# A change to a kernel

A Trainium2 kernel in raw Bass. Each change is traced through the code before it is run; then its result is given, and at the end why.

## The inputs

From the reference program:

~~~python
D_MODEL = 2048
BATCH = 1
SEQ = 512
DEPTH = 2
N_MIXERS = 2
N_ATTN_LAYERS = (DEPTH + 1) // 2
N_LRU_LAYERS = DEPTH // 2
HEAD_DIM = 64
N_HEADS = D_MODEL // HEAD_DIM
N_KV_HEADS = N_HEADS // 8
GROUP = N_HEADS // N_KV_HEADS
WINDOW = 128
BLOCK = 128
Q_W = N_HEADS * HEAD_DIM
KV_W = N_KV_HEADS * HEAD_DIM
ATTN_IN_W = Q_W + 2 * KV_W + Q_W
LRU_W = D_MODEL
LRU_BLOCK_W = 256
N_LRU_BLOCKS = LRU_W // LRU_BLOCK_W
CONV_W = 4
C_RG = 8.0
LRU_IN_W = 2 * LRU_W
NORM_EPS = 1e-6
MASK_VALUE = -1e30
kernel_name = "hybrid_swa_sink_rglru_interleaved"
_drawn_inputs = setup_inputs
def setup_inputs(seed: int = 0) -> dict:
    key = jax.random.key(seed)
    ks = jax.random.split(key, 16)
    f32 = jnp.float32
    nrm = lambda k, shape, fan_in: jax.random.normal(k, shape, f32) * (fan_in ** -0.5)
    x = jax.random.normal(ks[0], (BATCH, SEQ, D_MODEL), f32)
    norm_pre = 1.0 + 0.05 * jax.random.normal(ks[1], (DEPTH, D_MODEL), f32)
    norm_post = 1.0 + 0.05 * jax.random.normal(ks[2], (DEPTH, D_MODEL), f32)
    attn_w_in = nrm(ks[3], (N_ATTN_LAYERS, D_MODEL, ATTN_IN_W), D_MODEL)
    attn_w_out = nrm(ks[4], (N_ATTN_LAYERS, Q_W, D_MODEL), Q_W)
    attn_sinks = 0.5 * jax.random.normal(ks[5], (N_ATTN_LAYERS, N_HEADS), f32)
    lru_w_in = nrm(ks[6], (N_LRU_LAYERS, D_MODEL, LRU_IN_W), D_MODEL)
    lru_conv_w = nrm(ks[7], (N_LRU_LAYERS, CONV_W, LRU_W), CONV_W)
    lru_conv_b = 0.01 * jax.random.normal(ks[8], (N_LRU_LAYERS, LRU_W), f32)
    lru_w_a = nrm(ks[9], (N_LRU_LAYERS, N_LRU_BLOCKS, LRU_BLOCK_W, LRU_BLOCK_W), LRU_BLOCK_W)
    lru_b_a = 0.01 * jax.random.normal(ks[10], (N_LRU_LAYERS, N_LRU_BLOCKS, LRU_BLOCK_W), f32)
    lru_w_x = nrm(ks[11], (N_LRU_LAYERS, N_LRU_BLOCKS, LRU_BLOCK_W, LRU_BLOCK_W), LRU_BLOCK_W)
    lru_b_x = 0.01 * jax.random.normal(ks[12], (N_LRU_LAYERS, N_LRU_BLOCKS, LRU_BLOCK_W), f32)
    u = jax.random.uniform(ks[13], (N_LRU_LAYERS, LRU_W), f32, 0.9, 0.999)
    a0 = u ** (1.0 / C_RG)
    lru_lambda = jnp.log(a0) - jnp.log1p(-a0)
    lru_w_out = nrm(ks[14], (N_LRU_LAYERS, LRU_W, D_MODEL), LRU_W)
    return {
        "x": x, "norm_pre": norm_pre, "norm_post": norm_post,
        "attn_w_in": attn_w_in, "attn_w_out": attn_w_out, "attn_sinks": attn_sinks,
        "lru_w_in": lru_w_in, "lru_conv_w": lru_conv_w, "lru_conv_b": lru_conv_b,
        "lru_w_a": lru_w_a, "lru_b_a": lru_b_a, "lru_w_x": lru_w_x, "lru_b_x": lru_b_x,
        "lru_lambda": lru_lambda, "lru_w_out": lru_w_out,
    }
def setup_inputs(seed=0):
    import zlib
    import numpy as np
    out = dict(_drawn_inputs(seed))
    spreads = {}
    factors = {'attn_sinks': 3.428, 'lru_b_a': 50.218, 'lru_b_x': 24.845}
    for name, (base, spread) in spreads.items():
        noise = np.random.default_rng([zlib.crc32(name.encode()), seed]).standard_normal(out[name].shape)
        drawn = base * np.exp(spread * noise) if base else spread * noise
        out[name] = __import__('jax').numpy.asarray(drawn.astype(out[name].dtype))
    for name, factor in factors.items():
        out[name] = (out[name] * factor).astype(out[name].dtype)
    return out
~~~

## The kernel

This version passes the check below. Parts that the changes do not touch are left out, as marked.

~~~python
from contextlib import ExitStack
import concourse.bass as bass
from concourse import mybir
F32 = mybir.dt.float32
F32R = mybir.dt.float32r
ALU = mybir.AluOpType
ACT = mybir.ActivationFunctionType
AX_X = mybir.AxisListType.X
ds = bass.ds
P = 128
SEQ = 512
D = 2048
KT = D // P
ST = SEQ // P
HEAD = 64
# ... lines 16 to 18 left out
CHUNKS = D // 256
# ... lines 20 to 24 left out
DEPTH = 4
LRU_DEPTH = 3
U_V, U_K, U_Q = 0, 4, 8
U_ATT = 12
U_O1 = U_ATT + 8 * CHUNKS - 4
U_LRU = U_O1 + 40
U_O2 = U_LRU + 9 * CHUNKS
UNITS = U_O2 + 40
# ... lines 33 to 38 stand in the diff
def t_index(c, b, k):
    return 7 * c + (0 if b == 0 else 2 * b - 1 + k)
# ... lines 41 to 49 stand in the diff
        if slot(v) == slot(u):
            n += 16
            if U_LRU <= v < U_O2 and (v - U_LRU) % 9 == 8:
                n += 16
    return n
def build(nc, x, norm_pre, norm_post, w_in, w_out, sinks, l_in, conv_w, conv_b, w_a, b_a, w_x, b_x,
          lam, l_out, out):
    ctx = ExitStack()
    with ctx:
        base = (nc.sbuf_base + 63) // 64 * 64
        cursor = [base]
        def place(name, shape, dt, at=None):
# ... lines 62 to 64 left out
            if at is None:
                at = cursor[0]
                cursor[0] += (size + 31) // 32 * 32
            return nc.alloc_sbuf_tensor_at(name, shape, dt, offset=at)
        def sem(name):
            return ctx.enter_context(nc.semaphore(name))
        u_hi = place("u_hi", [P, KT, SEQ], F32R)
        u_lo = place("u_lo", [P, KT, SEQ], F32R)
# ... lines 73 to 84 left out
        eps = place("eps", [P, 1], F32)
        stat = place("stat", [P, 128], F32)
# ... lines 87 to 96 left out
        K = 1024
        gain_pre = place("gain_pre", [P, D], F32, y_at)
        un = place("un", [P, 2, D], F32, y_at + 8 * K)
# ... lines 100 to 127 left out
        bank = [ctx.enter_context(nc.psum_tensor(f"bank{i}", [P, 512], F32)) for i in range(8)]
        x_landed = [sem(f"x_landed{i}") for i in range(ST)]
        small_landed = sem("small_landed")
        row_landed = sem("row_landed")
        gain_spread = sem("gain_spread")
        gain_kept = sem("gain_kept")
# ... lines 134 to 136 left out
        raw_landed = [sem(f"raw_landed{i}") for i in range(DEPTH)]
        hi_done = sem("hi_done")
        lo_done = sem("lo_done")
        weights_used = sem("weights_used")
        consts_ready = sem("consts_ready")
# ... lines 142 to 145 left out
        sq_done = sem("sq_done")
        root_done = sem("root_done")
        sum_done = sem("sum_done")
        rstd_done = sem("rstd_done")
        scaled_done = sem("scaled_done")
        hg_done = sem("hg_done")
        h_ready = sem("h_ready")
        un_ready = sem("un_ready")
        u_turned = sem("u_turned")
        u_hi_done = sem("u_hi_done")
        u_lo_done = sem("u_lo_done")
# ... lines 157 to 164 left out
        gate_ready = sem("gate_ready")
# ... lines 166 to 190 left out
        xb_proj = sem("xb_proj")
# ... lines 192 to 211 left out
        LAM, B_A, B_X, CONV_B, CONV_W = 0, 16, 32, 48, 64
# ... lines 213 to 218 left out
        def _(sp):
            def load(s, u, free_after, src, parts=1):
                if free_after is not None:
                    sp.wait_ge(lo_done, free_after)
                dst = raw[:, s, :].rearrange("p (k n) -> p k n", n=src[0].shape[2])
                at = 0
                for part in src:
                    k = part.shape[1]
                    sp.dma_start(dst[:, at:at + k, :], part).then_inc(raw_landed[s], 16)
# ... lines 228 to 245 left out
            for v, r0, n in rows:
                sp.dma_start(vec_rows[r0:r0 + n * KT, :], v).then_inc(small_landed, 16)
# ... lines 248 to 288 left out
            for st in range(ST):
                for half in range(2):
                    sp.wait_ge(h_ready, 4 * (ST + st) + 2 * half + 2)
                    cols = slice(half * D // 2, (half + 1) * D // 2)
                    sp.dma_start(out[st * P:(st + 1) * P, cols], h[:, st, cols]).then_inc(stored, 16)
            sp.wait_ge(stored, 32 * ST)
        @block.gpsimd
        def _(pool):
            nc.gpsimd.memset(ones_row[:], 1.0).then_inc(consts_ready, 1)
            nc.gpsimd.memset(ident[:], 0.0).then_inc(consts_ready, 1)
            nc.gpsimd.memset(mask[:], 0.0).then_inc(consts_ready, 1)
            nc.gpsimd.memset(eps[:], EPS).then_inc(consts_ready, 1)
            pool.wait_ge(consts_ready, 4)
            nc.gpsimd.affine_select(out=ident[:], in_=ident[:], compare_op=ALU.not_equal, fill=1.0, base=0,
                                    pattern=[[-1, P]], channel_multiplier=1).then_inc(consts_ready, 1)
            nc.gpsimd.affine_select(out=mask[:], in_=mask[:], compare_op=ALU.is_ge, fill=MASKED, base=-1,
                                    pattern=[[1, 2 * P]], channel_multiplier=-1).then_inc(consts_ready, 1)
            pool.wait_ge(consts_ready, 6)
            nc.gpsimd.affine_select(out=mask[:], in_=mask[:], compare_op=ALU.is_ge, fill=MASKED, base=P,
                                    pattern=[[-1, 2 * P]], channel_multiplier=1).then_inc(consts_ready, 1)
            nc.gpsimd.memset(stat[:, 127:128], 0.0).then_inc(mix_ready, 1)
            nc.gpsimd.memset(stat[:, 125:126], 0.0).then_inc(ix_done, 1)
            def gate_mix(c):
                pool.wait_ge(pv_read, 4 * c + 4)
                pool.wait_ge(gate_ready, c + 2)
# ... lines 314 to 323 left out
            pool.dma_start(gain_pre[:], norm_pre[1:2, :].to_broadcast([P, D])).then_inc(pre2_landed, 16)
            pool.wait_ge(pre2_landed, 16)
            for st in range(ST):
                if st >= 2:
                    pool.wait_ge(u_turned, 4 * (ST + st - 1))
                for j in range(4):
                    cols = slice(512 * j, 512 * j + 512)
                    pool.wait_ge(h_ready, 4 * st + j + 1)
                    nc.gpsimd.tensor_tensor(un[:, st % 2, cols], h[:, st, cols], gain_pre[:, cols], ALU.mult)\
                        .then_inc(hg_done, 1)
                if st < 2:
                    pool.dma_start(x_again[st][:], x[(st + 2) * P:(st + 3) * P, :]).then_inc(again_landed[st], 16)
            def lru_product(j):
                pool.wait_ge(i_done, j + 1)
                nc.gpsimd.tensor_tensor(ig[:], ig[:], xc[:], ALU.mult).then_inc(ix_done, 1)
# ... lines 339 to 344 left out
        def _(act):
            def split_hi(s, u, landed_at, used):
                act.wait_ge(raw_landed[s], landed_at)
                if used is not None:
                    act.wait_ge(weights_used, used)
# ... lines 350 to 381 stand in the diff
            for t in range(2):
                for half in range(2):
                    nc.scalar.activation(kc[64 * half:64 * half + 64, 2 * t + 1, :],
                                         bank[4 + t][64:128, :], ACT.Copy).then_inc(k_kept, 1)
            def kg_build(c, group):
                act.wait_ge(k_kept, 8)
                nc.scalar.activation(kg_hi[:], kc[:, group, :], ACT.Copy).then_inc(kg_hi_done, 1)
            def v_build(c, group):
                act.wait_ge(v_kept, 4)
                nc.scalar.activation(v_both[:, :, 0:HEAD], vc[:, :, ds(group * HEAD, HEAD)], ACT.Copy)\
                    .then_inc(v_hi_done, 1)
            def q_kept(c):
                for t in range(2):
                    if t == 0:
                        act.wait_ge(q_proj, c + 1)
                    else:
                        act.wait_ge(weights_used, U_Q + 4 + 8 * c)
                    for odd in range(2):
                        rows = slice(HEAD * odd, HEAD * odd + HEAD)
                        nc.scalar.activation(q_both[rows, 2 * t + odd, :], bank[t][rows, :], ACT.Copy,
                                             scale=HEAD ** -0.5).then_inc(q_hi_done, 1)
# ... lines 403 to 420 left out
            def att_slot(c, s):
                for step in ATT_STEPS.get(s, ()):
                    if step[0] == "T":
# ... lines 424 to 427 left out
                        nc.scalar.activation(pt_hi[:, k, :], bank[6][:], ACT.Copy).then_inc(pt_hi_done, 1)
                    elif step[0] == "V":
                        act.wait_ge(pv_done, 4 * c + step[1] + 1)
                        nc.scalar.activation(pv_low[:], bank[7][HEAD:P, :], ACT.Copy).then_inc(pv_low_kept, 1)
# ... lines 432 to 434 left out
            def mix_split(layer, w):
                act.wait_ge(lmix_ready if layer else mix_ready, w + (1 if layer else 2))
                act.wait_ge(weights_used, (U_O2 - 1 if layer else U_O1) - 3 + w // 2)
                nc.scalar.activation(u_hi[:, 2 * w:2 * w + 2, :], mix[:, 2 * w:2 * w + 2, :], ACT.Copy)\
                    .then_inc(mix_hi, 1)
            def att_body(c, last):
                for s in range(8 if last else 16):
# ... lines 442 to 451 left out
                    if s == 8 or (last and s == 7):
                        act.wait_ge(mix_ready, c + 1)
                        for t in range(2):
                            if t == 0:
                                act.wait_ge(gate_proj, c + 1)
                            else:
                                act.wait_ge(weights_used, U_ATT + 4 + 8 * c)
# ... lines 459 to 469 left out
            def squares(layer, st, n):
                u0 = U_O2 if layer else U_O1
                if isinstance(n, int) and n == 3:
                    if st % 2:
                        act.wait_ge(weights_used, u0 + 24 + 8 * (st // 2) + 8)
                    else:
                        act.wait_ge(o_done, 11 * layer + 10 + st // 2)
                elif st == ST - 1:
                    act.wait_ge(weights_used, u0 + 8 * n + 8)
                else:
                    act.wait_ge(o_done, 11 * layer + 3 * n + st + 1)
                nc.scalar.activation(dump[:], bank[st][:], ACT.Square,
                                     accum_out=stat[:, ds(8 + 4 * st + n, 1)]).then_inc(o_squared, 1)
                act.wait_ge(o_squared, 16 * layer + 4 * n + st + 1)
            def root(kind, st):
                n = root_count(kind, st)
# ... lines 486 to 491 stand in the diff
                    nc.scalar.activation(dump[:], h[:, st, 512 * j:512 * j + 512], ACT.Square,
# ... lines 493 to 499 stand in the diff
                    if p == 5:
                        mix_split(layer, 7)
                    split(u0 + p + 3)
                with act.Fori(1, 3) as n:
                    for p in range(8):
                        if p == 0:
                            for st in range(ST):
                                squares(layer, st, n - 1)
                        u = u0 + 8 * n + p + 3
                        s = (u0 + p + 3) % DEPTH
                        split_hi(s, u, 32 * n + landed(u0 + 8 + p + 3) - 32, u - DEPTH + 1)
                for half in range(2):
                    for p in range(8):
                        u = u0 + 24 + 8 * half + p + 3
                        if half == 0 and p == 0:
                            for st in range(ST):
                                squares(layer, st, 2)
                        if half == 1 and p == 0:
                            squares(layer, 0, 3)
                            squares(layer, 1, 3)
                        if u < (U_LRU + 3 if layer == 0 else UNITS):
                            split(u)
                        if half == 1 and p in (0, 3):
                            st = p // 3
# ... lines 524 to 548 stand in the diff
                        split(U_LRU + 4 + 9 * j + p + 2)
                        return
                    u = U_LRU + 4 + 9 * j + p + 2
                    s = (4 + p + 2) % LRU_DEPTH
                    k0 = landed(U_LRU + 4 + p + 2)
                    per = landed(U_LRU + 13 + p + 2) - k0
                    split_hi(s, u, k0 + per * j, u - LRU_DEPTH + 1)
# ... lines 556 to 559 left out
                for t in range(2):
                    if t == 0:
                        act.wait_ge(xb_proj, j + 1)
                    else:
                        act.wait_ge(weights_used, U_LRU + 4 + 9 * j)
                    nc.scalar.activation(xc[:, t, :], bank[t][:], ACT.Identity, bias=column(CONV_B, t),
                                         scale=column(CONV_W + 3 * KT, t)).then_inc(conv_begun, 1)
                next_split(0)
                act.wait_ge(conv_tap, 6 * j + 6)
                nc.scalar.activation(xc_hi[:], xc[:], ACT.Copy).then_inc(xc_hi_done, 1)
# ... lines 570 to 572 left out
                for t in range(2):
                    if t == 0 and not last:
                        act.wait_ge(lgate_proj, j + 1)
                    else:
                        act.wait_ge(weights_used, U_LRU + 8 + 9 * j)
# ... lines 578 to 583 left out
                for t in range(2):
                    act.wait_ge(ri_proj, 3 * j + t + 1)
                    nc.scalar.activation(rg[:, t, :], bank[4 + t][:], ACT.Sigmoid, bias=column(B_A, t))\
                        .then_inc(r_done, 1)
                for t in range(2):
                    if t == 0:
                        act.wait_ge(ri_proj, 3 * j + 3)
                    else:
                        act.wait_ge(weights_used, U_LRU + 9 + 9 * j)
                    ins = nc.scalar.activation(ig[:, t, :], bank[6 + t][:], ACT.Sigmoid, bias=column(B_X, t))
                ins.then_inc(i_done, 1)
                act.wait_ge(r_done, 2 * j + 2)
                for t in range(2):
                    nc.scalar.activation(rg[:, t, :], rg[:, t, :], ACT.Tanh, scale=sp4[:, ds(2 * j + t, 1)])\
                        .then_inc(t_done, 1)
                if not last:
# ... lines 600 to 612 stand in the diff
            def split_lo(s, u):
                dve.wait_ge(hi_done, u + 1)
                nc.vector.tensor_tensor(w_lo[:, s, :], raw[:, s, :], w_hi[:, s, :].bitcast(F32), ALU.subtract)\
# ... lines 616 to 624 stand in the diff
                    nc.vector.tensor_tensor(at, bank[4 + j][:].rearrange("p (k s) -> p k s", k=4),
                                            u_hi[:, 4 * j:4 * j + 4, st * P:(st + 1) * P].bitcast(F32),
                                            ALU.subtract).then_inc(u_lo_done, 1)
            def reciprocal_root(kind, st, column):
                n = root_count(kind, st)
                rstd = stat[:, 40 + n:41 + n]
                dve.wait_ge(root_done, n)
                nc.vector.reciprocal(rstd, stat[:, column:column + 1]).then_inc(rstd_done, 1)
                dve.wait_ge(rstd_done, n)
# ... lines 634 to 655 stand in the diff
                if b < NB - 1:
                    dve.wait_ge(v_proj, b + 1)
                else:
                    dve.wait_ge(weights_used, U_V + 4)
                nc.vector.tensor_scalar(vc[:, b, :], bank[b][:, 0:KV_W], 0.5, None, ALU.mult).then_inc(v_kept, 1)
            norm_turned(2)
            norm_x(3)
            norm_turned(3)
            for b in range(NB - 1):
                keep_values(b)
            split(U_K)
            keep_values(NB - 1)
            for j in range(1, 7):
                split(U_K + j)
            dve.wait_ge(weights_used, U_K + 4)
# ... lines 671 to 704 left out
            def q_kept(c):
                for hd in range(4):
# ... lines 707 to 709 left out
                    nc.vector.scalar_tensor_tensor(out=q_both[low, hd, :], in0=bank[hd // 2][high, :],
                                                   scalar=HEAD ** -0.5, in1=q_both[high, hd, :].bitcast(F32),
                                                   op0=ALU.mult, op1=ALU.subtract).then_inc(q_lo_done, 1)
            kg_build(0, 0)
            v_build(0, 0)
            split(U_Q + 3)
            dve.wait_ge(vec_turned, 1)
            nc.vector.tensor_copy(vec[:], bank[6][:, 0:P]).then_inc(vec_ready, 1)
            dve.wait_ge(vec_ready, 1)
            nc.vector.scalar_tensor_tensor(out=soft[:, 0, :], in0=lamv, scalar=-1.0, in1=lamv,
                                           op0=ALU.mult, op1=ALU.min).then_inc(soft_step, 1)
            nc.vector.tensor_scalar(nsink[:], nsink[:], -1.0, None, ALU.mult).then_inc(soft_step, 1)
            split(U_Q + 4)
            softplus()
# ... lines 724 to 730 stand in the diff
                buf = b % 2
                dve.wait_ge(scores_done, e + 1)
                for t in range(2):
                    nc.vector.tensor_tensor(
                        probs[:, buf, 2 * t:2 * t + 2, 0:w],
                        bank[4 + t][:].rearrange("p (h k) -> p h k", h=2)[:, :, 0:w],
# ... lines 737 to 742 left out
                nc.vector.scalar_tensor_tensor(out=shift[:, buf, :], in0=row_max[:, buf, :], scalar=-1.0,
                                               in1=nsink[:, ds(4 * c, 4)], op0=ALU.mult, op1=ALU.min)\
# ... lines 745 to 784 left out
            def mix_split(layer, w):
                dve.wait_ge(mix_hi, CHUNKS * layer + w + 1)
                nc.vector.tensor_tensor(u_lo[:, 2 * w:2 * w + 2, :], mix[:, 2 * w:2 * w + 2, :],
                                        u_hi[:, 2 * w:2 * w + 2, :].bitcast(F32), ALU.subtract).then_inc(mix_lo, 1)
            def att_body(c, last):
                for s in range(8 if last else 16):
# ... lines 791 to 798 left out
                    if s == 8 or (last and s == 7):
                        for t in range(2):
                            dve.wait_ge(gate_tanh, 2 * c + t + 1)
                            ins = nc.vector.scalar_tensor_tensor(out=gate[:, t, :], in0=gate[:, t, :], scalar=1.0,
                                                                 in1=bank[2 + t][:], op0=ALU.add, op1=ALU.mult)
                        ins.then_inc(gate_ready, 1)
                if not last:
# ... lines 806 to 811 left out
            def copies(layer, st, n):
                y = h if layer == 0 else y2
                dve.wait_ge(o_squared, 16 * layer + 4 * n + st + 1)
                nc.vector.tensor_tensor(y[:, st, ds(512 * n, 512)], bank[st][:], gain_post[:, ds(512 * n, 512)],
                                        ALU.mult).then_inc(o_copied, 1)
            def total(kind, st, first):
# ... lines 818 to 826 stand in the diff
                for j in range(4):
                    cols = slice(512 * j, 512 * j + 512)
                    y, other = (y2[:, st, cols], h[:, st, cols]) if layer else (h[:, st, cols], x_again[st % 2][:, cols])
# ... lines 830 to 843 stand in the diff
                    if p == 5:
                        mix_split(layer, 7)
                    split(u0 + p + 3)
                dve.wait_ge(post_landed, 16 * (layer + 1))
                with dve.Fori(1, 3) as n:
                    for p in range(8):
                        if p == 0:
                            for st in range(ST):
                                copies(layer, st, n - 1)
                        split_lo((u0 + p + 3) % DEPTH, u0 + 8 * n + p + 3)
                for half in range(2):
                    for p in range(8):
                        u = u0 + 24 + 8 * half + p + 3
                        if half == 0 and p == 0:
                            for st in range(ST):
                                copies(layer, st, 2)
                        if half == 1 and p == 0:
                            copies(layer, 0, 3)
                            copies(layer, 1, 3)
                        if u < (U_LRU + 3 if layer == 0 else UNITS):
                            split(u)
# ... lines 865 to 892 stand in the diff
                    split_lo((4 + p + 2) % LRU_DEPTH if not last else slot(U_LRU + 4 + 9 * j + p + 2),
                             U_LRU + 4 + 9 * j + p + 2)
                dve.wait_ge(conv_begun, 2 * j + 2)
                for back in (1, 2, 3):
                    if back > 1:
                        dve.wait_ge(conv_tap, 6 * j + 2 * back - 2)
                    for t in range(2):
                        nc.vector.scalar_tensor_tensor(
                            out=xc[:, t, back:SEQ], in0=bank[t][:, 0:SEQ - back],
                            scalar=vec[:, ds(CONV_W + (3 - back) * KT + 2 * j + t, 1)], in1=xc[:, t, back:SEQ],
                            op0=ALU.mult, op1=ALU.add).then_inc(conv_tap, 1)
# ... lines 904 to 908 left out
                silu = lgate_last if last else lgate
                for t in range(2):
                    dve.wait_ge(lgate_tanh, 2 * j + t + 1)
                    nc.vector.scalar_tensor_tensor(out=silu[:, t, :], in0=silu[:, t, :], scalar=1.0,
                                                   in1=bank[2 + t][:], op0=ALU.add, op1=ALU.mult)\
                        .then_inc(lgate_ready, 1)
                next_split(4)
                if last:
                    for w in range(3):
# ... lines 918 to 929 stand in the diff
                nc.vector.tensor_tensor(bt[:], bt[:], decay[:], ALU.mult).then_inc(b_step, 1)
                dve.wait_ge(b_step, 2 * j + 1)
                nc.vector.tensor_scalar(decay[:], decay[:], 2.0, -1.0, ALU.mult, ALU.add).then_inc(a_done, 1)
                if not last:
                    next_split(7)
                dve.wait_ge(ix_done, j + 2)
                nc.vector.tensor_tensor(bt[:], bt[:], ig[:], ALU.mult).then_inc(b_step, 1)
                dve.wait_ge(a_done, j + 1)
                dve.wait_ge(b_step, 2 * j + 2)
                for t in range(2):
                    nc.vector.tensor_tensor_scan(rg[:, t, :], decay[:, t, :], bt[:, t, :], 0.0, ALU.mult, ALU.add)\
                        .then_inc(scan_done, 1)
                if not last:
                    next_split(8)
                dve.wait_ge(scan_done, 2 * j + 2)
                dve.wait_ge(lgate_ready, 2 * j + 2)
                nc.vector.scalar_tensor_tensor(out=mix[:, ds(2 * j, 2), :], in0=rg[:], scalar=0.5, in1=silu[:],
                                               op0=ALU.mult, op1=ALU.mult).then_inc(lmix_ready, 1)
# ... lines 948 to 954 stand in the diff
            def weights(s):
                return (w_hi[:, s, :].rearrange("p (k n) -> p k n", n=256),
                        w_lo[:, s, :].rearrange("p (k n) -> p k n", n=256))
            def three(out_ap, lhs_hi, lhs_lo, rhs_hi, rhs_lo, start, stop, shared=False):
                pe.matmul(out_ap, lhs_hi, rhs_hi, start=start, stop=False, skip_group_check=shared)
                pe.matmul(out_ap, lhs_hi, rhs_lo, start=False, stop=False, skip_group_check=shared)
                return pe.matmul(out_ap, lhs_lo, rhs_hi, start=False, stop=stop, skip_group_check=shared)
            def project_half(s, part, tile, half):
                hi, lo = weights(s)
                tokens = slice(256 * half, 256 * half + 256)
                for kk in range(4):
# ... lines 966 to 983 stand in the diff
                        pe.wait_ge(u_lo_done, g - 3)
                    for k in range(4):
                        ins = pe.transpose(bank[4 + j][:, k * P:(k + 1) * P],
                                           un[:, m % 2, (4 * j + k) * P:(4 * j + k + 1) * P], ident[:])
                    ins.then_inc(u_turned, 1)
            pe.wait_ge(consts_ready, 7)
            pe.wait_ge(row_landed, 16)
# ... lines 991 to 1003 stand in the diff
                        kt = 4 * j + kk
                        ins = three(bank[st][:, 0:KV_W], u_hi[:, kt, cols], u_lo[:, kt, cols], hi[:, kk, :],
                                    lo[:, kk, :], kt == 0, kt == KT - 1)
                    if st == ST - 1:
# ... lines 1008 to 1013 stand in the diff
                    ins = project(slot(U_K + j), j, 4, tile)
                ins.then_inc(weights_used, 1)
            pe.wait_ge(small_landed, 16 * 6)
            pe.transpose(bank[6][:, 0:P], vec_rows[:], ident[:]).then_inc(vec_turned, 1)
            pe.wait_ge(v_kept, 4)
            for j in range(4):
                pe.wait_ge(lo_done, U_Q + j + 1)
                for tile in range(2):
                    ins = project(slot(U_Q + j), j, 0, tile)
                    if tile:
                        ins.then_inc(weights_used, 1)
                    elif j == 3:
                        ins.then_inc(q_proj, 1)
            def scores(c, b):
# ... lines 1028 to 1034 left out
                for hd in range(4):
                    q = q_both[:, hd, b * P:(b + 1) * P]
                    at = bank[4 + hd // 2][:, 2 * P * (hd % 2):2 * P * (hd % 2) + 2 * P]
# ... lines 1038 to 1040 left out
            def turn_probs(c, b, k):
# ... lines 1042 to 1045 left out
                at = 0 if b == 0 else k * P
# ... lines 1047 to 1069 left out
            def att_body(c, last):
                for p in range(4 if last else 8):
                    pe.wait_ge(lo_done, U_ATT + 8 * c + p + 1)
                    gates = p < 4
                    if p == 0:
                        pe.wait_ge(gate_ready, c + 1)
                    if p == 4:
                        pe.wait_ge(q_lo_done, 4 * c + 4)
                    for tile in range(2):
                        ins = project(p % DEPTH, p % 4, 2 if gates else 0, tile)
                        if tile:
                            ins.then_inc(weights_used, 1)
# ... lines 1082 to 1087 left out
            def out_unit(s, p, tiles, done):
                hi = w_hi[:, s, :].rearrange("p (k n) -> p k n", n=512)
                lo = w_lo[:, s, :].rearrange("p (k n) -> p k n", n=512)
                for st in tiles:
                    cols = slice(st * P, (st + 1) * P)
                    for kk in range(2):
                        kt = 2 * p + kk
                        ins = three(bank[st][:], u_hi[:, kt, cols], u_lo[:, kt, cols], hi[:, kk, :], lo[:, kk, :],
                                    kt == 0, kt == KT - 1)
                    if st == tiles[-1]:
                        ins.then_inc(weights_used, 1)
# ... lines 1099 to 1101 left out
            def out_phase(layer, u0):
                b0 = 16 * layer
                for p in range(8):
                    pe.wait_ge(lo_done, u0 + p + 1)
                    pe.wait_ge(mix_lo, CHUNKS * layer + p + 1)
                    def attention(st, p=p):
                        if layer == 0 and p == 0 and st == 1:
                            pe.wait_ge(gate_ready, CHUNKS + 1)
# ... lines 1110 to 1112 left out
                with pe.Fori(1, 3) as n:
                    for p in range(8):
                        pe.wait_ge(lo_done, u0 + 8 * n + p + 1)
                        if p == 0:
                            pe.wait_ge(o_copied, b0 + 4 * n - 3)
                        def copied(st, p=p):
                            if p == 0 and st < ST - 1:
                                pe.wait_ge(o_copied, b0 + 4 * n - 3 + st + 1)
                        out_unit((u0 + p) % DEPTH, p, range(ST), copied)
                for half in range(2):
                    for p in range(8):
                        pe.wait_ge(lo_done, u0 + 24 + 8 * half + p + 1)
                        if p == 0:
                            pe.wait_ge(o_copied, b0 + 10 + 2 * half)
                        out_unit((u0 + p) % DEPTH, p, range(2 * half, 2 * half + 2), lambda st: None)
                        if layer == 0 and half == 1 and p in (5, 7):
# ... lines 1129 to 1149 stand in the diff
                    s = (4 + p) % LRU_DEPTH
                    pe.wait_ge(lo_done, U_LRU + 4 + 9 * j + p + 1)
                    if p == 4:
                        pe.wait_ge(xc_lo_done, j + 1)
                        hi, lo = weights(s)
                        for g in range(2):
                            for tile in range(2):
                                cols = slice(tile * P, (tile + 1) * P)
                                for kk in range(2):
                                    ins = three(bank[4 + 2 * g + tile][:], hi[:, 2 * g + kk, cols],
                                                lo[:, 2 * g + kk, cols], xc_hi[:, kk, :], xc_lo[:, kk, :],
                                                kk == 0, kk == 1)
                                if g and tile:
                                    ins.then_inc(weights_used, 1)
# ... lines 1164 to 1169 left out
                    for tile in range(2):
                        ins = project(s, p if gates else p - 5, 2 if gates else 0, tile)
                        if tile:
                            ins.then_inc(weights_used, 1)
                        elif p in (3, 8):
                            ins.then_inc(lgate_proj if gates else xb_proj, 1)
# ... lines 1176 to 1210 left out
~~~

## The check

Each version is built for the chip and then run in the instruction-level simulator with its race detector on. The run must end, and the outputs must be finite and agree with the reference within bounds. A version can fail by a data race, a semaphore race, a deadlock, NaN or inf, wrong values, a read of memory that it has not written, or a refusal by the build. The simulator fills memory that was never written with NaN and refuses most reads of bytes that still belong to an earlier tile. The race detector takes semaphore waits and drains, with what follows from them, as order. Queue order serves between TensorE's matmuls and transposes, except in the row-tile case below; on another engine it does not order a compute instruction's write after an earlier compute instruction's read, whatever the distance. It also counts as data races, when nothing orders them, two engines on one PSUM bank and 32-partition quadrant, reads included; two matmuls from different row tiles of one tiling mode into one bank and quadrant; and two Pool instructions in which different Q7 cores both read or both write the same 16 partitions, the cores being counted from each operand's start partition. A wait on an engine's compute instruction covers its earlier compute instructions. Most reads of SBUF or PSUM bytes last written under another tensor's name are refused, padding included.

## Change 1, to the kernel above

~~~diff
--- before.py
+++ after.py
@@ -33,6 +33,7 @@
 ATT_STEPS = {1: [("S", 0)], 3: [("S", 1)], 5: [("T", 0, 1)], 6: [("V", 0), ("S", 2)], 7: [("T", 1, 0)],
              8: [("T", 1, 1)], 9: [("V", 1), ("S", 3)], 10: [("T", 2, 0)], 11: [("T", 2, 1)], 12: [("V", 2)],
              13: [("T", 3, 0)], 14: [("T", 3, 1)], 15: [("V", 3)]}
+EARLY = 2
 ROOTS = ([("x", st) for st in range(4)]
          + [("A", 0), ("B", 0), ("A", 1), ("B", 1), ("A", 2), ("A", 3), ("B", 2), ("B", 3)]
          + [("C", st) for st in range(4)])
@@ -41,9 +42,9 @@
 def root_count(kind, st):
     return ROOTS.index((kind, st)) + 1
 def depth(u):
-    return DEPTH if u < U_LRU or u > U_O2 + 2 else LRU_DEPTH
+    return DEPTH if u < U_LRU + 4 or u > U_O2 + 2 else LRU_DEPTH
 def slot(u):
-    return (u - U_LRU) % LRU_DEPTH if U_LRU <= u < U_O2 else u % DEPTH
+    return (u - U_LRU) % LRU_DEPTH if U_LRU + 4 <= u < U_O2 else u % DEPTH
 def landed(u):
     n = 0
     for v in range(u + 1):
@@ -350,32 +351,36 @@
                 nc.scalar.activation(w_hi[:, s, :], raw[:, s, :], ACT.Copy).then_inc(hi_done, 1)
             def split(u):
                 split_hi(slot(u), u, landed(u), u - depth(u) + 1 if u >= depth(u) else None)
-            def norm_turned(m):
+            def norm_turned(m, groups=range(4)):
                 st = m % ST
-                for j in range(4):
+                for j in groups:
                     g = 4 * m + j
                     act.wait_ge(u_turned, g + 1)
                     nc.scalar.activation(u_hi[:, 4 * j:4 * j + 4, st * P:(st + 1) * P],
                                          bank[4 + j][:].rearrange("p (k s) -> p k s", k=4), ACT.Copy)\
                         .then_inc(u_hi_done, 1)
-            act.wait_ge(consts_ready, 7)
-            for j in range(4):
-                act.wait_ge(gain_spread, j + 1)
-                nc.scalar.activation(gain_pre[:, 512 * j:512 * j + 512], bank[j][:], ACT.Copy)\
-                    .then_inc(gain_kept, 1)
-            for st in range(ST):
+            def norm_root(st):
                 act.wait_ge(x_landed[st], 16)
                 nc.scalar.activation(square[:], h[:, st, :], ACT.Square, accum_out=stat[:, 2 * st:2 * st + 1])\
                     .then_inc(sq_done, 1)
                 act.wait_ge(sq_done, st + 1)
                 nc.scalar.activation(stat[:, 2 * st + 1:2 * st + 2], stat[:, 2 * st:2 * st + 1], ACT.Sqrt,
                                      bias=eps[:, 0:1], scale=1.0 / D).then_inc(root_done, 1)
-                if st < 2:
-                    split(U_V + 2 * st)
-                    split(U_V + 2 * st + 1)
-                if st:
-                    norm_turned(st - 1)
-            norm_turned(ST - 1)
+            act.wait_ge(consts_ready, 4)
+            nc.scalar.activation(stat[:, 124:125], eps[:, 0:1], ACT.Sqrt)
+            norm_root(0)
+            split(U_V)
+            norm_turned(0, range(2))
+            split(U_V + 1)
+            norm_turned(0, range(2, 4))
+            norm_root(1)
+            split(U_V + 2)
+            split(U_V + 3)
+            norm_turned(1)
+            norm_root(2)
+            norm_turned(2)
+            norm_root(3)
+            norm_turned(3)
             for j in range(7):
                 split(U_K + j)
             act.wait_ge(weights_used, U_K + 4)
@@ -486,6 +491,13 @@
                 act.wait_ge(sum_done, n - ST)
                 nc.scalar.activation(stat[:, 80 + n:81 + n], stat[:, 60 + n:61 + n], ACT.Sqrt,
                                      bias=eps[:, 0:1], scale=1.0 / D).then_inc(root_done, 1)
+            def scale(st):
+                n = root_count("B", st)
+                act.wait_ge(rstd_done, n)
+                for j in range(4):
+                    at = un[:, st % 2, 512 * j:512 * j + 512]
+                    act.wait_ge(hg_done, 4 * st + j + 1)
+                    nc.scalar.activation(at, at, ACT.Copy, scale=stat[:, 40 + n:41 + n]).then_inc(un_ready, 1)
             def residual_squares(st):
                 for j in range(4):
                     act.wait_ge(h_ready, 4 * st + j + 1)
@@ -493,7 +505,7 @@
                                          accum_out=stat[:, 100 + 4 * st + j:101 + 4 * st + j]).then_inc(sq_done, 1)
                     act.wait_ge(sq_done, ST + 4 * st + j + 1)
             def out_phase(layer, u0, extra):
-                for p in range(8):
+                for p in range(EARLY * layer, 8):
                     extra(p)
                     if p < 4:
                         mix_split(layer, p + 3)
@@ -524,25 +536,38 @@
                             root("C" if layer else "A", st)
                             if layer == 0:
                                 residual_squares(st)
+                        if layer == 0 and half == 1 and p in (1, 4):
+                            root("B", p // 4)
                         if layer == 0 and half == 1 and p in (2, 5):
-                            root("B", p // 5)
-                            norm_turned(ST + p // 5)
+                            scale(p // 5)
+                        if layer == 0 and half == 1 and p == 4:
+                            norm_turned(ST)
                 squares(layer, 2, 3)
                 squares(layer, 3, 3)
                 root("C" if layer else "A", 2)
                 root("C" if layer else "A", 3)
                 if layer == 0:
-                    for st in (2, 3):
-                        residual_squares(st)
-                    for st in (2, 3):
-                        root("B", st)
-                        norm_turned(ST + st)
+                    norm_turned(ST + 1)
+                    split(U_LRU + 3)
+                    residual_squares(2)
+                    root("B", 2)
+                    scale(2)
+                    residual_squares(3)
+                    root("B", 3)
+                    norm_turned(ST + 2)
+                    scale(3)
+                    norm_turned(ST + 3)
             def att_tail(p):
                 for s in (8 + 2 * p, 9 + 2 * p):
                     att_slot(CHUNKS - 1, s)
             out_phase(0, U_O1, att_tail)
-            for p in range(3):
+            for p in range(1, 3):
                 split(U_LRU + p + 3)
+            def early_output_splits(steps):
+                split(U_O2 + 2)
+                for p in range(steps):
+                    mix_split(1, p + 3)
+                    split(U_O2 + p + 3)
             def lru_body(j, last):
                 def next_split(p):
                     if last:
@@ -600,13 +625,14 @@
                     next_split(5)
                 act.wait_ge(t_done, 2 * j + 2)
                 nc.scalar.activation(bt[:], rg[:], ACT.Sqrt, scale=4.0).then_inc(root_t_done, 1)
+                if last:
+                    early_output_splits(EARLY)
                 if not last:
                     for p in (6, 7, 8):
                         next_split(p)
             with act.Fori(0, CHUNKS - 1) as j:
                 lru_body(j, False)
             lru_body(CHUNKS - 1, True)
-            split(U_O2 + 2)
             out_phase(1, U_O2, lambda p: None)
         @block.vector
         def _(dve):
@@ -616,9 +642,9 @@
                     .then_inc(lo_done, 1)
             def split(u):
                 split_lo(slot(u), u)
-            def norm_turned(m):
+            def norm_turned(m, groups=range(4)):
                 st = m % ST
-                for j in range(4):
+                for j in groups:
                     g = 4 * m + j
                     at = u_lo[:, 4 * j:4 * j + 4, st * P:(st + 1) * P]
                     dve.wait_ge(u_hi_done, g + 1)
@@ -634,22 +660,31 @@
                 return rstd
             def norm_x(st):
                 if st == 0:
-                    dve.wait_ge(gain_kept, 4)
+                    keep_gain(0)
                 rstd = reciprocal_root("x", st, 2 * st + 1)
                 if st >= 2:
                     dve.wait_ge(u_turned, 4 * (st - 1))
                 for j in range(4):
                     cols = slice(512 * j, 512 * j + 512)
+                    if st == 0:
+                        if j:
+                            keep_gain(j)
+                        dve.wait_ge(gain_kept, j + 1)
                     nc.vector.scalar_tensor_tensor(out=un[:, st % 2, cols], in0=h[:, st, cols], scalar=rstd,
                                                    in1=gain_pre[:, cols], op0=ALU.mult, op1=ALU.mult)\
                         .then_inc(un_ready, 1)
-            split(0)
+            def keep_gain(j):
+                dve.wait_ge(gain_spread, j + 1)
+                nc.vector.tensor_copy(gain_pre[:, 512 * j:512 * j + 512], bank[j][:]).then_inc(gain_kept, 1)
+            nc.vector.memset(stat[:, 126:127], 0.0).then_inc(gate_ready, 1)
             norm_x(0)
-            split(1)
-            norm_turned(0)
-            split(2)
+            split(U_V)
+            norm_turned(0, range(2))
+            split(U_V + 1)
+            norm_turned(0, range(2, 4))
             norm_x(1)
-            split(3)
+            split(U_V + 2)
+            split(U_V + 3)
             norm_turned(1)
             norm_x(2)
             def keep_values(b):
@@ -724,7 +759,6 @@
             split(U_Q + 5)
             split(U_Q + 6)
             q_kept(0)
-            nc.vector.memset(stat[:, 126:127], 0.0).then_inc(gate_ready, 1)
             def mask_max(c, b):
                 e = 4 * c + b
                 w = P if b == 0 else 2 * P
@@ -818,9 +852,10 @@
                 n = root_count(kind, st)
                 nc.vector.tensor_reduce(stat[:, 60 + n:61 + n], stat[:, first:first + 4], AX_X, ALU.add)\
                     .then_inc(sum_done, 1)
-            def residual(layer, st):
+            def output_root(layer, st):
                 kind = "C" if layer else "A"
-                rstd = reciprocal_root(kind, st, 80 + root_count(kind, st))
+                return reciprocal_root(kind, st, 80 + root_count(kind, st))
+            def residual(layer, st, rstd):
                 dve.wait_ge(o_copied, 16 * layer + 13 + st)
                 if layer == 0:
                     dve.wait_ge(again_landed[st % 2], 16 * (st // 2 + 1))
@@ -830,14 +865,11 @@
                     nc.vector.scalar_tensor_tensor(out=h[:, st, cols], in0=y, scalar=rstd, in1=other,
                                                    op0=ALU.mult, op1=ALU.add).then_inc(h_ready, 1)
             def next_norm(st):
-                rstd = reciprocal_root("B", st, 80 + root_count("B", st))
-                for j in range(4):
-                    at = un[:, st % 2, 512 * j:512 * j + 512]
-                    dve.wait_ge(hg_done, 4 * st + j + 1)
-                    nc.vector.tensor_scalar(at, at, rstd, None, ALU.mult).then_inc(un_ready, 1)
-                norm_turned(ST + st)
+                dve.wait_ge(sq_done, ST + 4 * st + 4)
+                total("B", st, 100 + 4 * st)
+                reciprocal_root("B", st, 80 + root_count("B", st))
             def out_phase(layer, u0, extra):
-                for p in range(8):
+                for p in range(EARLY * layer, 8):
                     extra(p)
                     if p < 4:
                         mix_split(layer, p + 3)
@@ -865,28 +897,32 @@
                         if half == 1 and p in (0, 3):
                             st = p // 3
                             total("C" if layer else "A", st, 8 + 4 * st)
-                            residual(layer, st)
-                        if layer == 0 and half == 1 and p in (2, 5):
-                            st = p // 5
-                            dve.wait_ge(sq_done, ST + 4 * st + 4)
-                            total("B", st, 100 + 4 * st)
-                            next_norm(st)
+                            residual(layer, st, output_root(layer, st))
+                        if layer == 0 and half == 1 and p in (1, 4):
+                            next_norm(p // 4)
+                        if layer == 0 and half == 1 and p == 4:
+                            norm_turned(ST)
                 copies(layer, 2, 3)
                 copies(layer, 3, 3)
                 total("C" if layer else "A", 2, 16)
                 total("C" if layer else "A", 3, 20)
-                residual(layer, 2)
-                residual(layer, 3)
                 if layer == 0:
-                    for st in (2, 3):
-                        dve.wait_ge(sq_done, ST + 4 * st + 4)
-                        total("B", st, 100 + 4 * st)
-                        next_norm(st)
+                    norm_turned(ST + 1)
+                    split(U_LRU + 3)
+                rstds = [output_root(layer, st) for st in (2, 3)]
+                residual(layer, 2, rstds[0])
+                if layer == 0:
+                    next_norm(2)
+                residual(layer, 3, rstds[1])
+                if layer == 0:
+                    next_norm(3)
+                    norm_turned(ST + 2)
+                    norm_turned(ST + 3)
             def att_tail(p):
                 for s in (8 + 2 * p, 9 + 2 * p):
                     att_slot(CHUNKS - 1, s)
             out_phase(0, U_O1, att_tail)
-            for p in range(3):
+            for p in range(1, 3):
                 split(U_LRU + p + 3)
             def lru_body(j, last):
                 def next_split(p):
@@ -918,12 +954,17 @@
                         mix_split(1, w)
                 dve.wait_ge(t_done, 2 * j + 2)
                 nc.vector.tensor_scalar(decay[:], rg[:], 1.0, None, ALU.add).then_inc(one_plus_t, 1)
-                if not last:
+                if last:
+                    split(U_O2 + 2)
+                else:
                     next_split(5)
                 dve.wait_ge(one_plus_t, j + 1)
                 for t in range(2):
                     nc.vector.reciprocal(decay[:, t, :], decay[:, t, :]).then_inc(q_recip, 1)
-                    if t == 0 and not last:
+                    if last:
+                        mix_split(1, t + 3)
+                        split(U_O2 + t + 3)
+                    elif t == 0:
                         next_split(6)
                 dve.wait_ge(q_recip, 2 * j + 2)
                 dve.wait_ge(root_t_done, j + 1)
@@ -948,7 +989,6 @@
             with dve.Fori(0, CHUNKS - 1) as j:
                 lru_body(j, False)
             lru_body(CHUNKS - 1, True)
-            split(U_O2 + 2)
             out_phase(1, U_O2, lambda p: None)
         @block.tensor
         def _(pe):
@@ -966,18 +1006,19 @@
                     kt = 4 * part + kk
                     cols = slice(tile * P, (tile + 1) * P)
                     ins = three(bank[tile][:, tokens], hi[:, kk, cols], lo[:, kk, cols], u_hi[:, kt, tokens],
-                                u_lo[:, kt, tokens], kt == 0 and half == 0, False, shared=True)
+                                u_lo[:, kt, tokens], kt == 0 and half == 0, kt == KT - 1 and half == 1,
+                                shared=True)
                 return ins
-            def project(s, part, banks, tile, shared=False):
+            def project(s, part, banks, tile):
                 hi, lo = weights(s)
                 for kk in range(4):
                     kt = 4 * part + kk
                     cols = slice(tile * P, (tile + 1) * P)
                     ins = three(bank[banks + tile][:], hi[:, kk, cols], lo[:, kk, cols], u_hi[:, kt, :],
-                                u_lo[:, kt, :], kt == 0, kt == KT - 1, shared)
+                                u_lo[:, kt, :], kt == 0, kt == KT - 1)
                 return ins
-            def turn(m):
-                for j in range(4):
+            def turn(m, groups=range(4)):
+                for j in groups:
                     g = 4 * m + j
                     pe.wait_ge(un_ready, g + 1)
                     if g >= 4:
@@ -991,13 +1032,12 @@
             for j in range(4):
                 pe.matmul(bank[j][:], ones_row[:], gain_row[:, 512 * j:512 * j + 512], start=True, stop=True)\
                     .then_inc(gain_spread, 1)
+            turn(0)
+            pe.wait_ge(gain_kept, 4)
             for st in range(ST):
-                turn(st)
-                pe.wait_ge(u_lo_done, 4 * st + 4)
-                if st == 0:
-                    pe.wait_ge(gain_kept, 4)
                 cols = slice(st * P, (st + 1) * P)
                 for j in range(4):
+                    pe.wait_ge(u_lo_done, 4 * st + j + 1)
                     pe.wait_ge(lo_done, U_V + j + 1)
                     hi, lo = weights(slot(U_V + j))
                     for kk in range(4):
@@ -1008,6 +1048,8 @@
                         ins.then_inc(weights_used, 1)
                     elif j == 3:
                         ins.then_inc(v_proj, 1)
+                    if j and st < ST - 1:
+                        turn(st + 1, range(j - 1, j) if j < 3 else range(2, 4))
             for j in range(4):
                 pe.wait_ge(lo_done, U_K + j + 1)
                 for tile in range(2):
@@ -1129,21 +1171,21 @@
                             turn(ST + (p - 5) // 2)
             pe.wait_ge(q_lo_done, 4 * CHUNKS)
             out_phase(0, U_O1)
-            pe.wait_ge(u_lo_done, 4 * (ST + 2))
-            for j in range(3):
+            for j in range(4):
+                pe.wait_ge(u_lo_done, 4 * (ST + 1) + j + 1)
                 pe.wait_ge(lo_done, U_LRU + j + 1)
                 for tile in range(2):
                     project_half(slot(U_LRU + j), j, tile, 0)
-                if j:
-                    turn(ST + 1 + j)
-            pe.wait_ge(u_lo_done, 8 * ST)
-            for j in range(3):
+                if j >= 2:
+                    turn(ST + j)
+            for j in range(4):
+                pe.wait_ge(u_lo_done, 4 * (2 * ST - 1) + j + 1)
                 for tile in range(2):
                     ins = project_half(slot(U_LRU + j), j, tile, 1)
-                ins.then_inc(weights_used, 1)
-            pe.wait_ge(lo_done, U_LRU + 4)
-            project(slot(U_LRU + 3), 3, 0, 0, shared=True).then_inc(xb_proj, 1)
-            project(slot(U_LRU + 3), 3, 0, 1, shared=True).then_inc(weights_used, 1)
+                    if tile:
+                        ins.then_inc(weights_used, 1)
+                    elif j == 3:
+                        ins.then_inc(xb_proj, 1)
             pe.wait_ge(o_copied, 16)
             def lru_body(j, last):
                 for p in range(5 if last else 9):
~~~

### Trace

1. The diff, hunk by hunk:
   - `EARLY = 2`.
   - `depth`/`slot`: units 112 to 115 move to four slots.
   - ACT start: `norm_root`, split groups, a Sqrt into `stat[:, 124:125]`, `consts_ready` 4.
   - ACT `scale(st)`: in place on `un`, increments `un_ready`.
   - ACT `out_phase`: new order of root B, scale and norm_turned.
   - ACT tail splits unit 115; `range(1, 3)` follows; `early_output_splits` is added.
   - DVE start: `keep_gain`, early `gate_ready` memset.
   - DVE `output_root`/`residual`/`next_norm` are rearranged.
   - DVE last LRU body splits 186 to 188 early.
   - PE: `project_half` stop flag, `turn(m, groups)`, interleaved V loop, four units in halves.

2. Constants: U_O1 = 72, U_LRU = 112, U_O2 = 184, UNITS = 224. Units 112..115 sit in slots 0,1,2,3. Unit 116 goes to slot (4)%3 = 1 and waits `weights_used` 114, so unit 113, its predecessor there, is used. Unit 117 goes to slot 2 and waits 115 (unit 114). Unit 118 goes to slot 0 and waits 116, which covers unit 112. Unit 115 goes to slot 3 and waits 112, so unit 111 is used. `landed` uses the same `slot`, and the loop's `k0` and `per` derive from it. The slot arithmetic is consistent.

3. Start, constants. Is `consts_ready` 4 enough for ACT? Pool's fifth increment follows `pool.wait_ge(consts_ready, 4)`, so 4 means all four memsets, `eps` included. Column 124 lies outside the printed ranges (0-7, 8-23, 41-56, 65-76, 85-96, 100-115) and no printed line reads it.

4. Start, gain. `keep_gain(j)` waits `gain_spread` j+1, then reads bank j; the multiply waits `gain_kept` j+1. PE overwrites banks 0..3 only after `pe.wait_ge(gain_kept, 4)`. One PSUM input with an SBUF output is legal for VectorE.

5. Start, progress.
   - `turn(0)` needs `un_ready` 1..4, from `norm_x(0)` after `root_done` 1. ACT splits unit 0, reads groups 0,1, splits unit 1, reads groups 2,3; DVE follows the same order.
   - PE at st=0, j=1 then runs `turn(1, range(0,1))`, needing `un_ready` 5 and `u_lo_done` 1. DVE reaches `norm_x(1)` after `split(U_V + 1)` and groups 2,3; ACT reaches `norm_root(1)` likewise. Neither needs PE beyond `turn(0)`.
   - j=2 needs `lo_done` 3, from the split after `norm_x(1)`. j=3 turns groups 2,3, completing `u_turned` 8 for `norm_turned(1)`.
   - st=2 repeats this with `turn(3)`. st=3 turns nothing and waits `u_lo_done` 13..16, so K's write of banks 4,5 follows the last DVE reads. No cycle appears.

6. Each V matmul reads kt = 4j+kk of its own token tile; group j of `norm_turned` writes exactly kt 4j..4j+3, and `u_lo_done` 4*st+j+1 covers it. `norm_x(2)` rewrites `un` slot 0 after `u_turned` 4, and `norm_x(3)` rewrites slot 1 after 8.

7. Does the early `gate_ready` open banks 2,3 too soon? The first gate projection now effectively has no wait there. Those banks were last read by `keep_values(2)` and `keep_values(3)`, and PE waits `v_kept` 4 before the Q units. Banks 0,1 keep their own wait, `q_lo_done`. Every later `gate_ready` value comes from DVE, in order.

8. O1 half 1. Root order: total A0 at p=0, B0 at 1, A1 at 3, B1 at 4; ACT's roots match, and both match ROOTS. Scale(0) is at p=2. At p=4 ACT has split unit 107+4 = 111, then waits u_turned 17. PE's `turn(4)` follows p=5 (unit 109), already split; p=7 needs unit 111, also split. `turn(5)` needs `u_lo_done` 17..20 from DVE at p=4, and `un_ready` 21..24 from scale(1) at p=5. Progress holds.
   The `u_hi` writes for st 0,1 start after PE entered half 1, which reads only tiles 2,3.

9. `scale` reads `stat` after `rstd_done` n and each `un` block after `hg_done` 4*st+j+1. Pool refills slot 0 only after `u_turned` 20 and slot 1 after 24. `un_ready` passes from DVE (1..16) to ACT (17 on); ACT has seen `u_turned` 16 by then, so the increments are ordered.

10. O1 tail. DVE: totals A2, A3, norm_turned(5), split 115, roots A2, A3, residual 2, B2, residual 3, B3, norm_turned 6, 7. ACT: roots A2, A3, norm_turned(5), split 115, squares 2, B2, scale 2, squares 3, B3, norm_turned 6, scale 3, norm_turned 7. `residual_squares(3)` needs DVE residual 3, which needs next_norm(2), which needs root B2: already issued. Pool's third block waits `u_turned` 20 and `h_ready`. `turn(6)` sits after j=2 with `un_ready` 25..28; `turn(7)` sits after j=3, needing `u_lo_done` 25..28. PE j=3 needs unit 115, split before either wait. No cycle.

11. Do banks 0,1 in `project_half` still hold an unread result? `u_lo_done` 21 follows both DVE copies (st 0,1, n 3), which follow ACT's squares. The start flag clears the bank's bits once per bank (kt 0, half 0). Half 1's columns have clear bits, so the first write overwrites and later ones add, as the Trainium skill's PSUM page describes for a group sharing a bank on disjoint columns. Each unit increments `weights_used` once, in half 1, tile 1; `xb_proj` comes from j=3, tile 0, after every bank 0 matmul.

12. Slot 3 is now live for unit 115. Could an LRU buffer overlay it? `xc` tile 0 is written at `xb_proj` 1, while tile 1 still reads slot 3; later buffers follow `weights_used` 116 through ACT. The placements and the SP load lines are left out, so no fault can be shown.

13. Last LRU body. ACT after `bt`: split 186, mix 3, split 187, mix 4, split 188, the same ACT order as before. Split 187 waits `weights_used` 184, so unit 183, the last gate product, is used. DVE's `split_lo` of 187 waits `hi_done` 188, so it inherits that. Mix 3 needs `weights_used` 183-3+1 = 181, which is unit 180, the last reader of kt 6,7. Mix 4 needs 182, covering kt 8,9.
    Can split 188 hang? It waits 185, PE's unit 184 in the output phase. That needs `lo_done` 185 and `mix_lo` 9, both earlier on DVE; conv taps and the `lgate_ready` increments are earlier too. The extra waits in the omitted `attention` lines are not visible. `out_phase` resumes at p=2 with mix 5 and unit 189, so nothing is skipped or done twice.

14. Weighing: no printed line gives a race, a cycle or a wrong count. The riskiest new access is slot 3 during unit 115 and again at early unit 187. The printed closures are `weights_used` 116 before ACT's tile-1 pass and `weights_used` 184 before the w_hi write; the overlay of `xc` stays unseen. The forecast is a pass, with residual risk in the hidden placements.

Verdict before the run: it passes the check (chance of passing: 80 in 100).

### Result

The version passed the check.

## Why change 1 passed

A near version deadlocked:

~~~text
DeadlockException: Deadlock detected!
simulate(): machine quiescent with 9 timeline(s) still parked — deadlock:
  Core 0: DVE waits for an instruction of its own.
  The program has branches, so an instruction said to be still to come may never run.
  Core 0: DVE is stuck at I-2692 (EventSemaphore, just before kernel.py:658): rstd_done (Sem127) is 10 and must be >= 11. DVE I-2693 (Reciprocal, kernel.py:658) would add 1, but comes 1 instruction after this wait, on the same engine; 5 more instructions would add to it.
[cut]
~~~

From that version to this one:

~~~diff
--- before.py
+++ after.py
@@ -853,7 +853,8 @@
                 nc.vector.tensor_reduce(stat[:, 60 + n:61 + n], stat[:, first:first + 4], AX_X, ALU.add)\
                     .then_inc(sum_done, 1)
-            def residual(layer, st):
+            def output_root(layer, st):
                 kind = "C" if layer else "A"
-                rstd = reciprocal_root(kind, st, 80 + root_count(kind, st))
+                return reciprocal_root(kind, st, 80 + root_count(kind, st))
+            def residual(layer, st, rstd):
                 dve.wait_ge(o_copied, 16 * layer + 13 + st)
                 if layer == 0:
@@ -897,5 +898,5 @@
                             st = p // 3
                             total("C" if layer else "A", st, 8 + 4 * st)
-                            residual(layer, st)
+                            residual(layer, st, output_root(layer, st))
                         if layer == 0 and half == 1 and p in (1, 4):
                             next_norm(p // 4)
@@ -909,8 +910,9 @@
                     norm_turned(ST + 1)
                     split(U_LRU + 3)
-                residual(layer, 2)
+                rstds = [output_root(layer, st) for st in (2, 3)]
+                residual(layer, 2, rstds[0])
                 if layer == 0:
                     next_norm(2)
-                residual(layer, 3)
+                residual(layer, 3, rstds[1])
                 if layer == 0:
                     next_norm(3)
~~~

The place most easily broken is the tail of layer 0's output phase. `rstd_done` is a plain count, and `reciprocal_root` waits for `n = root_count(kind, st)`. DVE must therefore issue its reciprocals in `ROOTS` order: A2 is 9, A3 10, B2 11, B3 12. This rule comes from the code.

The line that keeps it is `rstds = [output_root(layer, st) for st in (2, 3)]`, which brings the count to 10 before `next_norm(2)` and `next_norm(3)` take it to 11 and 12. ACT issues `root_done` in the same order.

In the near version `residual(layer, 2)` issued only A2's reciprocal, number 9. `next_norm(2)` issued B2's, making 10, and then waited for 11. A3's reciprocal stood behind that wait in `residual(layer, 3)`, on the same engine. The message shows this: `rstd_done` is 10 and must be >= 11, with a DVE Reciprocal one instruction later. The five further ones fit B3 and the four C roots. The stuck wait is B2's: `reciprocal_root` waits for `rstd_done` n, and B2 is the only entry of `ROOTS` whose n is 11.

At p = 0, 1, 3 and 4 of half 1, A0, B0, A1 and B1 take 5 to 8, which also matches.

On a chip. No chip run of this version is shown, and a pass in the simulator leaves that open.

The trace in hindsight. The forecast was right. Step 10 lists DVE's order as "roots A2, A3, residual 2, B2, residual 3, B3", which is the deciding order, and step 8 matched the first four to `ROOTS`. Step 10, though, argued only about cross-engine progress and never counted `rstd_done` 9, 10, 11, 12, so the near failure's self-wait was left untested.



Step 12 rested on left-out placements, and step 13 left the hidden `attention` waits open. The result settles both for this simulator run: no race was reported on slot 3, and no hang at unit 188.

To carry over. When a change moves calls that each wait for a fixed position in a shared semaphore count, list the engine's increments in their new order against the table of positions, because a wait whose missing increment comes later on the same engine never ends.
